# A change to a kernel

A Trainium2 kernel in raw Bass. Each change is traced through the code before it is run; then its result is given, and at the end why.

## The inputs

From the reference program:

~~~python
D_MODEL = 1024
BATCH = 1
SEQ = 256
DEPTH = 1
NORM_EPS = 1e-6
GDN_HEADS = 4
GDN_HEAD_DIM = 128
GDN_WIDTH = GDN_HEADS * GDN_HEAD_DIM
GDN_CONV = 4
GDN_CHUNK = 64
NSA_HEADS = 8
NSA_KV_GROUPS = 2
NSA_GROUP_HEADS = NSA_HEADS // NSA_KV_GROUPS
NSA_HEAD_DIM = 64
NSA_WIDTH = NSA_HEADS * NSA_HEAD_DIM
NSA_KV_WIDTH = NSA_KV_GROUPS * NSA_HEAD_DIM
CMP_BLOCK = 32
CMP_STRIDE = 16
CMP_HIDDEN = 128
SEL_BLOCK = 64
SEL_COUNT = 16
WINDOW = 512
Q_BLOCK = 128
ROPE_THETA = 500000.0
ROPE_DIM = NSA_HEAD_DIM // 4
FORCED_SCORE = 1000.0
NEG_INF = -1e30
FFN_HIDDEN = -(-8 * D_MODEL // (3 * 256)) * 256
IN_SIZES = (3 * GDN_WIDTH, GDN_WIDTH, GDN_HEADS, GDN_HEADS,
            NSA_WIDTH, NSA_KV_WIDTH, NSA_KV_WIDTH, NSA_KV_WIDTH, NSA_KV_WIDTH, NSA_KV_WIDTH, NSA_KV_WIDTH,
            3 * NSA_HEADS, D_MODEL, D_MODEL)
IN_WIDTH = 4 * GDN_WIDTH + 2 * GDN_HEADS + NSA_WIDTH + 6 * NSA_KV_WIDTH + 3 * NSA_HEADS + 2 * D_MODEL
D_MIX = D_MODEL
HEAD_DIM = 64
TOP_K = 2
def setup_inputs(seed=0):
    out = dict(first_inputs(seed))
    for name, value in second_inputs(seed + 1).items():
        if name != "x":
            out[name + "_2"] = value
    return out
def setup_inputs(seed=0):
    import zlib
    import numpy as np
    out = dict(_drawn_inputs(seed))
    spreads = {}
    factors = {'cmp_pos_k': 8.0,
     'cmp_pos_v': 5.399,
     'f_b_in_2': 2.828,
     'f_freq_2': 3.152,
     'norm2_g_2': 3.166,
     'b_group_2': 5.32,
     'b_router_2': 6.145,
     'final_g_2': 2.954}
    for name, (base, spread) in spreads.items():
        noise = np.random.default_rng([zlib.crc32(name.encode()), seed]).standard_normal(out[name].shape)
        drawn = base * np.exp(spread * noise) if base else spread * noise
        out[name] = jnp.asarray(drawn.astype(out[name].dtype))
    for name, factor in factors.items():
        out[name] = (out[name] * factor).astype(out[name].dtype)
    return out
~~~

## The kernel

This version passes the check below. Parts that the changes do not touch are left out, as marked.

~~~python
from contextlib import ExitStack
import concourse.bass as bass
from concourse import mybir
F32 = mybir.dt.float32
I32 = mybir.dt.int32
ALU = mybir.AluOpType
ACT = mybir.ActivationFunctionType
AX_X = mybir.AxisListType.X
P = 128
T = 256
NB = T // P
D = 1024
KT = D // P
# ... lines 14 to 30 left out
NHT = DH2 // P
# ... lines 32 to 39 left out
BANK = 512
# ... lines 41 to 53 left out
C_FB = C_FBIAS + NHT
# ... lines 55 to 70 left out
SHARED = {
# ... lines 72 to 90 left out
    "mix_tensor": [("four_projected", 2), ("scale_wide", 1), ("four1_made", 4), ("four2_made", 1), ("fo_summed", 1), ("z_turned", 2),
# ... lines 92 to 94 left out
    "mix_vector": [("scale_spread", 1), ("z_ready", 1), ("fo_mean", 1), ("fo_normed", 1), ("prod_ready", 1), ("y_hy_ready", 1), ("hy_mean", 2),
# ... lines 96 to 100 left out
PLACE = {stage: (name, sum(n for _, n in stages[:i])) for name, stages in SHARED.items() for i, (stage, _) in enumerate(stages)}
def since(stage, n):
    return PLACE.get(stage, (stage, 0))[1] + n
# ... lines 104 to 116 left out
def two_layer_program(nc, dram, dump=None):
    with ExitStack() as ctx:
        sig = Signals(nc, ctx)
# ... lines 120 to 189 left out
        turned = lambda q, part: sum(b + 1 for b, _, _ in JOBS[:q]) + part
# ... lines 191 to 200 left out
        K_LO, K_HI = slice(0, KT // 2), slice(KT // 2, KT)
# ... lines 202 to 223 left out
        h_block = lambda k, b: hT[:, (K_LO, K_HI)[k], TOK[b]]
        def in_block(c, k, h):
            return ring[:, c % 4, :].rearrange("p (k n) -> p k n", n=BANK)[:, (K_LO, K_HI)[k], h * 256:(h + 1) * 256]
# ... lines 227 to 262 left out
        zT = m_unit[1].rearrange("p (c t) -> p c t", t=T)
# ... lines 264 to 274 left out
        y_fo = silu_z.rearrange("p b n -> p (b n)").rearrange("p (c t) -> p c t", t=T)
# ... lines 276 to 329 left out
        def item_steps(pe):
# ... lines 331 to 338 left out
            def turn(bank, part):
                for c in range(2):
                    m = pe.transpose(ps[:, bank, c * P:(c + 1) * P], part[:, c * P:(c + 1) * P], ident)
# ... lines 342 to 344 left out
            def gate_up(w, tiles=range(KT)):
                for k in tiles:
# ... lines 347 to 409 left out
        stream = [("w_in", n) for n in range(11)] + [("cmp", 0), ("branch", 0), ("branch", 1), ("w_out", 0), ("w_out", 1)]
        where = {what: (n % 4, n // 4 + 1) for n, what in enumerate(stream)}
        def arrived(eng, what):
            slot, use = where[what]
            eng.wait_ge(sig(f"slot{slot}_loaded"), 16 * use)
            return ring[:, slot, :]
        def wait_used(eng, what):
            kind, i = what
            name, n = {"w_in": ("qkv_projected", 2) if i < 1 else ("block_made", 7 * i) if i < 6 else ("projected", 2 * (i - 6) + 2), "cmp": ("hid_made", 1),
                       "branch": ("branch_made", 2 * i + 2), "w_out": ("w_out_made", i + 3)}[kind]
            eng.wait_ge(sig(name), since(name, n))
        @block.sync
        def _(sp):
            sp.dma_start(x[:, 0, :], dram["x"][:, 0, :]).then_inc(sig("x0_loaded"), 16)
            sp.dma_start(squares[:, IDENT, :], dram["squares"][:, IDENT, :]).then_inc(sig("ident_loaded"), 16)
            sp.dma_start(cols, dram["cols"]).then_inc(sig("cols_loaded"), 16)
            sp.dma_start(x[:, 1, :], dram["x"][:, 1, :]).then_inc(sig("x1_loaded"), 16)
            for n, what in enumerate(stream):
                slot, use = where[what]
                if n >= 4:
                    wait_used(sp, stream[n - 4])
                dst = ring[:, slot, :]
                kind, i = what
                if kind == "w_in" and i == 6:
# ... lines 434 to 440 stand in the diff
                elif kind == "cmp":
                    src = dram["cmp_w1"].rearrange("p v a n -> p (v a n)")
                elif kind == "branch":
                    src = dram["w_branch"][i].rearrange("p k n -> p (k n)")
                else:
                    src = dram["w_out"][i].rearrange("p k n -> p (k n)")
                sp.dma_start(dst, src).then_inc(sig(f"slot{slot}_loaded"), 16)
                if n == 2:
                    sp.dma_start(squares[:, 1:, :], dram["squares"][:, 1:, :]).then_inc(sig("squares_loaded"), 16)
                if n == 1:
                    sp.dma_start(rows, dram["rows"]).then_inc(sig("rows_loaded"), 16)
                    sp.dma_start(rope, dram["rope"]).then_inc(sig("nsa_const_loaded"), 16)
                    sp.dma_start(vis, dram["vis"]).then_inc(sig("nsa_const_loaded"), 16)
                    sp.dma_start(cmp_w2, dram["cmp_w2"]).then_inc(sig("nsa_const_loaded"), 16)
                    sp.dma_start(filt_in, dram["filt_in"]).then_inc(sig("filter_small_loaded"), 16)
                    sp.dma_start(filt_mid, dram["filt_mid"].rearrange("p a n -> p (a n)")).then_inc(sig("filter_small_loaded"), 16)
                    sp.dma_start(w_route_wide, dram["w_route"]).then_inc(sig("mix_const_loaded"), 16)
            sp.wait_ge(sig("o_made"), N_CHUNK)
            for name, dst in (("dft_fwd", own[:, 0, :]), ("dft_par", own[:, 1, 0:2 * T]), ("decay", own[:, 4, :])):
                sp.dma_start(dst, dram[name].rearrange("p a n -> p (a n)")).then_inc(sig("filter_loaded"), 16)
            sp.dma_start(filt_out, dram["filt_out"]).then_inc(sig("filter_loaded"), 16)
            wait_used(sp, ("branch", 0))
            def load_gate_up(n):
                sp.dma_start(ring[:, n % 3, :], dram["w_gu"][n].rearrange("p k h n -> p (k h n)")).then_inc(sig(f"gu{n % 3}_loaded"), 16)
            def load_down(n):
                sp.dma_start(dn_home[n], dram["w_dn"][n].rearrange("p f n -> p (f n)")).then_inc(sig(f"dn{n // 2}_loaded"), 16)
            def load_in2(c):
                slot = IN2_SLOTS[c]
                sp.dma_start(ring[:, slot, :], dram["w_in2"][c].rearrange("p k n -> p (k n)")).then_inc(sig(f"slot{slot}_loaded"), 16)
            load_gate_up(0)
            sp.wait_ge(sig("ob_turned"), NB)
            sp.dma_start(emb, dram["emb"]).then_inc(sig("filter_small_loaded"), 16)
            wait_used(sp, ("branch", 1))
            for name, dst in (("dft_inv", own[:, 2, :]), ("dft_time", own[:, 3, :])):
                sp.dma_start(dst, dram[name].rearrange("p a n -> p (a n)")).then_inc(sig("mix_const_loaded"), 16)
# ... lines 476 to 506 left out
            for half, slot in enumerate(OUT2_SLOTS):
                sp.wait_ge(sig("last_product"), since("last_product", 7))
                sp.dma_start(ring[:, slot, :], dram["w_out2"][half].rearrange("p k n -> p (k n)")).then_inc(sig(f"slot{slot}_loaded"), 16)
            def load_part(par, expert, n, slot, signal=None):
                src = dram["w_exp"][expert].rearrange("p i n -> p (i n)")[:, n * 4096:(n + 1) * 4096] if isinstance(expert, int) \
                    else dram["w_exp"][bass.ds(expert, 1)].rearrange("e p i n -> p (e i n)")[:, n * 4096:(n + 1) * 4096]
                sp.dma_start(ring[:, slot, :], src).then_inc(sig(signal or f"item{par}_{n}_loaded"), 16)
# ... lines 514 to 520 left out
            def load_spare(n, first, end, to):
                src = dram["w_exp"][SPARE_ITEM].rearrange("p i n -> p (i n)")[:, n * 4096 + first * DE:n * 4096 + end * DE]
                sp.dma_start(to, src).then_inc(sig("spare_loaded"), 16)
            sp.wait_ge(sig("u2_projected"), 6)
            for n, slot in enumerate(FIRST_SLOTS):
# ... lines 526 to 531 left out
            gate = dram["w_exp"][EXTRA_ITEM].rearrange("p i n -> p (i n)")
# ... lines 533 to 537 left out
            down = dram["w_exp"][SPARE_ITEM].rearrange("p i n -> p (i n)")[:, 8192:12288]
# ... lines 539 to 557 left out
            last = dram["w_exp"][LAST].rearrange("p i n -> p (i n)")
# ... lines 559 to 574 left out
            for i in range(1, 3):
                at = slice((i + 1) * 1024, (i + 2) * 1024)
                sp.dma_start(ring[:, ITEM_SLOTS[1][1], at], last[:, 4096:8192][:, at]).then_inc(sig(f"last_up{i}_loaded"), 16)
            sp.wait_ge(sig("item_down_made"), N_EXP - 2)
            for i in range(2):
                sp.dma_start(ring[:, ITEM_SLOTS[1][2], i * 2048:(i + 1) * 2048], last[:, 8192 + i * 2048:8192 + (i + 1) * 2048])\
                  .then_inc(sig(f"last_down{i}_loaded"), 16)
# ... lines 582 to 584 left out
            with sp.If(n_over > 0):
                with sp.Fori(0, n_over) as i:
                    sp.wait_ge(sig("over_next"), i + 1)
                    expert = sp.value_load(table_i[0:1, bass.ds(i, 1)], min_val=0, max_val=N_EXP - 1)
                    for n, slot in enumerate(ITEM_SLOTS[0]):
                        sp.dma_start(ring[:, slot, :], dram["w_exp"][bass.ds(expert, 1)].rearrange("e p i n -> p (e i n)")[:, n * 4096:(n + 1) * 4096])\
                          .then_inc(sig("over_loaded"), 16)
            for half in range(2):
                for b, signal in ((1, "out_vector"), (0, "out_scalar")):
                    at = slice(half * BANK, (half + 1) * BANK)
                    sp.wait_ge(sig(signal), half + 1)
                    sp.dma_start(dram["out"][:, b, at], x[:, b, at]).then_inc(sig("out_stored"), 16)
            sp.wait_ge(sig("out_stored"), 16 * 2 * NB)
        @block.gpsimd
        def _(pool):
# ... lines 600 to 602 left out
            for t in (inv, invT):
                for r in DIAGONAL:
                    pool.tensor_copy(t[r].rearrange("p b h n -> p (b h) n"), spread(ident[r, r], 1, NB * H_GDN)).then_inc(sig("inverse_started"), 1)
# ... lines 606 to 609 left out
        def _(pe):
            def transposes(bank, sources, signal):
                for n, s in enumerate(sources):
                    m = pe.transpose(ps[:, bank, n * P:(n + 1) * P], s, ident)
                m.then_inc(sig(signal), 1)
# ... lines 615 to 619 left out
            def project_block(c, b):
                w = arrived(pe, ("w_in", c)).rearrange("p (k n) -> p k n", n=BANK)
                width = 288 if c == 6 else BANK
                n = 2 * (c - 6) + b
                if n >= 4:
                    pe.wait_ge(sig("projected_out"), n - 3)
# ... lines 626 to 629 left out
            def project(c):
                for b in range(NB):
                    project_block(c, b)
            def last_gate(b, bank, first, end):
                w = arrived(pe, ("w_in", 10)).rearrange("p (k n) -> p k n", n=BANK)
                for k in range(first, end):
                    m = pe.matmul(ps[:, bank, :], hT[:, k, b * P:(b + 1) * P], w[:, k, :], start=(k == 0), stop=(k == KT - 1))
                if end == KT:
                    m.then_inc(sig("projected"), 1)
            def keep_busy(widths):
                for width in widths:
                    pe.matmul(ps[:, 7, 0:width], zeros[:, 0:P], zeros[:, 0:width], start=True, stop=True)
            pe.wait_ge(sig("warm_ready"), since("warm_ready", 1))
            keep_busy((BANK, BANK, BANK))
            pe.wait_ge(sig("ident_loaded"), 16)
            for b in range(NB):
                if b:
                    keep_busy((BANK,))
                pe.wait_ge(sig(f"x{b}_loaded"), 16)
                for half in range(2):
# ... lines 650 to 669 stand in the diff
                    out = in_bank(c, bank)
                    for k in range(KT // 2):
                        lhs = left[:, k, i * P:(i + 1) * P] if c < 3 else left[:, k, :]
                        m = pe.matmul(out[:, i * P:(i + 1) * P] if c < 3 else out, lhs, right[:, k, :],
                                      start=start and i == 0 and k == 0, stop=(k == KT // 2 - 1), skip_group_check=True)
                m.then_inc(sig("block_made"), 1)
            def project_blocks(c):
                summed, copied = 4 * (c - 1), 3 * (c - 1)
                arrived(pe, ("w_in", c))
                if c < 3:
                    a, b = (lambda row, k: in_block(c, k, row)), h_block
                    left, right = in_sums[c], h_right
                else:
                    a, b = (lambda row, k: h_block(k, row)), (lambda k, col: in_block(c, k, col))
                    left, right = h_left, in_sums[c]
                if c == 1:
                    pe.wait_ge(sig("h_scaled"), since("h_scaled", 1))
                elif c == 2:
                    pe.wait_ge(sig("qkv_out"), 2)
                else:
# ... lines 690 to 721 left out
                    pe.matmul(pair(6)[:, b, h, :], beta_lhs[:, b, h, :], ident, start=True, stop=True)
            pe.wait_ge(sig("projected_out"), 2)
            gt = g_tok.rearrange("p b h -> p (b h)")
            pe.matmul(ps[:, 2, 0:8], sq(CUM), gt, start=True, stop=True)
            pe.matmul(ps[:, 2, 8:16], sq(SAME), gt, start=True, stop=True).then_inc(sig("gc_ready"), 1)
            project_block(7, 1)
            pe.wait_ge(sig("gc_read"), since("gc_read", 1))
            project(8)
            pe.wait_ge(sig("kb_ready"), since("kb_ready", 1))
            pe.wait_ge(sig("gc_out"), since("gc_out", 1))
            for b in range(NB):
                for h in range(H_GDN):
                    pe.matmul(pair(4)[:, b, h, :], kT[:, b, h, :], kbT[:, b, h, :], start=True, stop=True)
                    m = pe.matmul(pair(6)[:, b, h, :], kT[:, b, h, :], qT[:, b, h, :], start=True, stop=True)
            m.then_inc(sig("kk_ready"), 1)
            project_block(9, 0)
            for n, (src, done) in enumerate(((kT, "a_ready"), (vT, "qk_ready"))):
                pe.wait_ge(sig(done), since(done, 1))
                for b in range(NB):
                    for h in range(H_GDN):
# ... lines 742 to 750 stand in the diff
                    for s in range(2):
                        for g in range(NSA_G):
                            for b in range(NB):
                                for l2 in range(2):
                                    at = (2 * s + g) * P + b * CHUNK
                                    m = pe.matmul(ps[l2 * NSA_D:(l2 + 1) * NSA_D, 7, at:at + CHUNK], nsa[:, b, 8 + 2 * s + g, :],
                                                  ident[:, l2::2], start=True, stop=True)
                    m.then_inc(sig("pairs_made"), 1)
                    for b in range(NB):
                        transposes(4 + b, [nsa[:, b, 2 * r:2 * r + 2, :].rearrange("p h d -> p (h d)") for r in range(NSA_R)], "nq_turned")
                    transposes(6, [nsa[:, b, h:h + 2, :].rearrange("p h d -> p (h d)") for h in (12, 16) for b in range(NB)], "nk_turned")
                elif t == 1:
                    w1 = arrived(pe, ("cmp", 0)).rearrange("p (s a n) -> p s a n", s=2, a=CMP_A)
                    pe.wait_ge(sig("pairs_ready"), since("pairs_ready", 1))
                    pe.wait_ge(sig("nq_ready"), since("nq_ready", 2))
                    for i in range(CMP_A // 2):
                        for j in range(4):
                            s, a = j // 2, 2 * i + j % 2
                            m = pe.matmul(ps[32 * j:32 * (j + 1), 4, 0:P], pairs_all[:, s, a, :], w1[:, s, a, :],
                                          start=(i == 0), stop=(i == CMP_A // 2 - 1))
# ... lines 771 to 817 left out
                    for g in range(NSA_G):
                        gp = slice(g * NSA_D, (g + 1) * NSA_D)
                        m = pe.matmul(ps[:, 4 + g, rr * nk:(rr + 1) * nk], nqT[gp, 2 * half + rr, b * P:(b + 1) * P],
                                      nkT[gp, kind, 0:nk], start=True, stop=True)
                m.then_inc(sig("scores_made"), 1)
            def job_turn(q):
                b = JOBS[q][0]
                pe.wait_ge(sig("probs_ready"), q + 1)
                if q:
                    pe.wait_ge(sig("o_job_out"), q)
                else:
                    pe.wait_ge(sig("projected_out"), 9)
                for part in range(b + 1):
                    transposes(6 + part, [probs[q % 2][:, n * P:(n + 1) * P] for n in range(4 * part, 4 * part + 4)], "probs_turned")
            def job_output(q):
                b, kind, half = JOBS[q]
                for h in range(4):
                    if h in (0, 2):
                        pe.wait_ge(sig("probsT_ready"), turned(q, 1 + (h // 2) * b))
                    for kb in range(b + 1):
                        m = pe.matmul(ps[:, 6 + h // 2, (h % 2) * NSA_D:(h % 2 + 1) * NSA_D], probsT[:, h * (b + 1) + kb, :],
# ... lines 839 to 844 stand in the diff
                    last_gate(0, 6, *GATE_STEPS[n])
                for b in range(NB):
                    pe.wait_ge(sig("off_ready"), NB * n + b + 1)
                    if n:
                        pe.wait_ge(sig("inverse_ready"), NB * (n - 1) + b + 1)
                    for h in range(H_GDN):
# ... lines 851 to 857 stand in the diff
                        for r in DIAGONAL:
                            if n < N_LEVEL - 1:
                                pe.matmul(diag(2, b)[r, h, :], invT[r, b, h, :], mid[r, b, h, :], start=True, stop=True)
                            m = pe.matmul(diag(0, b)[r, h, :], mid[r, b, h, :], invT[r, b, h, :], start=True, stop=True)
                    m.then_inc(sig("step_made"), 1)
                attention_step(2 * n + 1)
            for b in range(NB):
                pe.wait_ge(sig("inverse_ready"), NB * (N_LEVEL - 1) + b + 1)
                for h in range(H_GDN):
                    for r in DIAGONAL:
                        m = pe.matmul(pair(0)[r, b, h, :], invT[r, b, h, :], vb[r, b, h, :], start=True, stop=True)
                m.then_inc(sig("uw_made"), 1)
            for b in range(NB):
                for h in range(H_GDN):
                    for n, r in enumerate(DIAGONAL):
                        m = pe.matmul(by_half(n)[:, b, h, :], kbg[r, b, h, :], invT[r, b, h, :], start=True, stop=True)
            m.then_inc(sig("uw_made"), 1)
            attention_step(2 * N_LEVEL)
            heads = range(H_GDN)
            for c in range(N_CHUNK):
                b, r = c // 2, slice(CHUNK * (c % 2), CHUNK * (c % 2) + CHUNK)
                if c:
                    attention_step(2 * N_LEVEL + 2 * c)
# ... lines 881 to 900 left out
                attention_step(2 * N_LEVEL + 2 * c + 1)
            pe.wait_ge(sig("o_copied"), since("o_copied", 1))
            for t, steps in zip(range(2 * N_LEVEL + 2 * N_CHUNK, OUTPUTS_TURNED), ((0, 1), (1, 5), (5, 6), (6, KT))):
                attention_step(t)
# ... lines 905 to 917 left out
            attention_step(OUTPUTS_TURNED)
# ... lines 919 to 921 left out
            attention_step(OUTPUTS_TURNED + 1)
# ... lines 923 to 926 left out
            pe.wait_ge(sig("projected_out"), 11)
# ... lines 928 to 974 left out
            for ct in range(NHT):
                m = pe.matmul(ps[:, 3, ct:ct + 1], kern_abs[:, 0, 0, ct * P:(ct + 1) * P], cols[:, C_ONE:C_ONE + 1], start=True, stop=True)
# ... lines 977 to 999 left out
            def gate_up(n):
                w, s, done = gu_weights(n), gu_sums(n), 3 * (n - 1)
                main, p2, p5, p3 = (made_half(n, j) for j in range(4))
                pe.wait_ge(sig(f"gu{n % 3}_loaded"), 16 * (n // 3 + 1))
# ... lines 1004 to 1007 left out
                product(main, w[:, K_LO, 0, :], hT[:, K_LO, TOK[0]], True)
# ... lines 1009 to 1021 left out
            def down(n, order):
# ... lines 1023 to 1025 left out
                pe.wait_ge(sig(f"dn{n // 2}_loaded"), 32 if n < N_FC - 1 else 16)
# ... lines 1027 to 1038 left out
            for n in range(N_FC - 1):
                down(n, (2, 3, 4, 5, 1, 6, 7))
            down(N_FC - 1, (1, 6, 7, 5, 2, 3, 4))
            def mix_weights(slot):
                pe.wait_ge(sig(f"slot{slot}_loaded"), 16 * (len(stream) // 4 + 1 if slot < 4 else 1))
            pe.wait_ge(sig("filter_loaded"), 64)
            pe.wait_ge(sig("low_banks_read"), since("low_banks_read", 1))
            pe.wait_ge(sig("kern_split"), since("kern_split", 1))
            for b in range(NB):
                for i in range(2):
                    m = pe.matmul(ps[:, 2 * b + i, :], dft_par[:, b, i * P:(i + 1) * P], kern[:, i, b, :], start=True, stop=True)
            m.then_inc(sig("kernF_made"), 1)
            for b in range(NB):
                pe.wait_ge(sig("x3_step"), b + 1)
                for half in range(2):
                    transposes(4 + 2 * b + half, [x[:, b, (4 * half + n) * P:(4 * half + n + 1) * P] for n in range(4)], "x3_turned")
            def project_fourier():
                mix_weights(IN2_SLOTS[3])
                w = ring[:, IN2_SLOTS[3], :].rearrange("p (k n) -> p k n", n=BANK)
                for b in range(NB):
                    pe.wait_ge(sig("h3_ready"), since("h3_ready", 2 * b + 2))
# ... lines 1060 to 1065 stand in the diff
                mix_weights(slot)
                w = ring[:, slot, :].rearrange("p (k n) -> p k n", n=BANK)
                if n in (2, 3):
                    pe.wait_ge(sig("four_ready"), since("four_ready", n - 1))
# ... lines 1070 to 1075 stand in the diff
                                      start=(k == 0), stop=(k == KT - 1))
                m.then_inc(sig("u2_projected"), 1)
            def project_mixed(banks, tiles, src, first, last):
                for b, half in banks:
                    mix_weights(OUT2_SLOTS[half])
                    w = ring[:, OUT2_SLOTS[half], :].rearrange("p (k n) -> p k n", n=BANK)
                    for k in tiles:
                        m = pe.matmul(ps[:, 4 + 2 * b + half, :], src[:, k % NHT, b * P:(b + 1) * P], w[:, k, :],
                                      start=first and k == tiles[0], stop=last and k == tiles[-1], skip_group_check=True)
                return m
            project_fourier()
            pe.wait_ge(sig("kernF_ready"), since("kernF_ready", 1))
            pe.wait_ge(sig("scale_spread"), since("scale_spread", 1))
            for b in range(NB):
                m = pe.matmul(ps[:, 3, b * P:(b + 1) * P], spread_scale[:, b, :], ident, start=True, stop=True)
            m.then_inc(sig("scale_wide"), 1)
            project_hyena(0)
            project_hyena(1)
            pe.wait_ge(sig("mix_const_loaded"), 48)
            pe.wait_ge(sig("four_ready"), since("four_ready", NB))
            pe.wait_ge(sig("scale_ready"), since("scale_ready", 1))
            for ct in range(NHT):
                for b in range(NB):
                    m = pe.matmul(ps[:, ct, :], u_four[:, b, ct * P:(ct + 1) * P], dft_time[:, b, :], start=(b == 0), stop=(b == NB - 1))
                m.then_inc(sig("four1_made"), 1)
            project_hyena(2)
            project_hyena(3)
            pe.wait_ge(sig("four1_ready"), since("four1_ready", NHT))
            for ct in range(NHT):
                at = ps[:, ct // 2, (ct % 2) * T:(ct % 2 + 1) * T]
                pe.matmul(at, sq(DFT_C), four1[:, ct, 0:T], start=True, stop=False)
                m = pe.matmul(at, sq(DFT_S), four1[:, ct, T:2 * T], start=False, stop=True)
            m.then_inc(sig("four2_made"), 1)
            project_hyena(4)
            pe.wait_ge(sig("fo_squared"), since("fo_squared", 1))
            for half in range(2):
# ... lines 1112 to 1121 stand in the diff
                for b in range(NB):
                    m = pe.matmul(ps[:, f, :], dft_fwd[:, b, f * P:(f + 1) * P], z_tok[:, b, :], start=(b == 0), stop=(b == NB - 1))
# ... lines 1124 to 1136 stand in the diff
                m = pe.matmul(ps[:, 2 + half, :], sq(SAME), y_sq_hy[:, half * BANK:(half + 1) * BANK], start=True, stop=True)
            m.then_inc(sig("hy_summed"), 1)
            project_mixed([(1, 1)], range(NHT, KT), y_fo, True, False).then_inc(sig("y_fo_used"), 1)
            every = [(b, half) for b in range(NB) for half in range(2)]
            for k in range(2):
                pe.wait_ge(sig("hy_normed"), since("hy_normed", k + 1))
                project_mixed(every, range(k, k + 1), y_hy, False, False)
            pe.wait_ge(sig("hy_normed"), since("hy_normed", 4))
            for half, b in SIDES:
                project_mixed([(b, half)], range(2, 4), y_hy, False, True).then_inc(sig("out2_made"), 1)
            for n, (half, b) in enumerate(SIDES):
                    pe.wait_ge(sig("x4_summed"), n + 1)
                    transposes(2 * half + b, [x[:, b, (4 * half + n) * P:(4 * half + n + 1) * P] for n in range(4)], "x4_turned")
            for b in range(NB):
                for half in range(2):
                    if b == 0:
                        pe.wait_ge(sig("h4_scalar"), half + 1)
                    else:
                        pe.wait_ge(sig("h4_ready"), since("h4_ready", half + 1))
                    for k in range(4 * half, 4 * half + 4):
# ... lines 1157 to 1187 left out
            def item(par, n, tiles, gu_loaded, down_slot, down_loaded, first=False):
# ... lines 1189 to 1191 left out
                item_gate_up(tiles).then_inc(sig("item_gu_made"), 1)
# ... lines 1193 to 1220 left out
            def last_item(par, n):
# ... lines 1222 to 1224 left out
                for i, tiles in enumerate((range(4), range(4, 6), range(6, KT))):
                    pe.wait_ge(sig(f"last_up{i}_loaded"), 16)
                    m = item_gate_up(w, tiles)
# ... lines 1228 to 1235 left out
                for i in range(2):
                    pe.wait_ge(sig(f"last_down{i}_loaded"), 16)
# ... lines 1238 to 1276 left out
        def _(act):
# ... lines 1278 to 1281 left out
            for b in range(NB):
                act.wait_ge(sig(f"x{b}_loaded"), 16)
# ... lines 1284 to 1289 left out
            for c in IN_BLOCKS:
                for j, after in enumerate((1, 3, 5)):
# ... lines 1292 to 1306 left out
            for b in range(NB):
# ... lines 1308 to 1310 left out
                act.activation(ctl[:, b, 28:32], ps[:, 2 + b, 284:288], ACT.Copy).then_inc(sig("projected_out"), 1)
# ... lines 1312 to 1319 left out
            def merge_gates(first, end):
                for n in range(first, end):
                    branch, half, b = (n - 8) // 4, (n - 8) // 2 % 2, n % 2
                    columns_out(n, merge[:, b, branch, half * BANK:(half + 1) * BANK], ACT.Sigmoid).then_inc(sig("projected_out"), 1)
# ... lines 1324 to 1330 left out
            def attention_step(t):
                if t == 0:
                    for b in range(NB):
                        act.wait_ge(sig("nq_turned"), since("nq_turned", b + 1))
                        act.activation(nqT[:, :, b * P:(b + 1) * P], ps[:, 4 + b, :].rearrange("p (r t) -> p r t", t=P), ACT.Copy)\
                           .then_inc(sig("nq_ready"), 1)
                    act.wait_ge(sig("nk_turned"), since("nk_turned", 1))
                    act.activation(nkT.rearrange("p s t -> p (s t)"), ps[:, 6, :], ACT.Copy).then_inc(sig("nk_ready"), 1)
                elif t == 1:
                    act.wait_ge(sig("hid_made"), since("hid_made", 1))
                    act.activation(hid_part, ps[:, 4, 0:P], ACT.Copy).then_inc(sig("hid_ready"), 1)
                elif t == 2:
                    act.wait_ge(sig("hid_zeroed"), since("hid_zeroed", 1))
                    act.wait_ge(sig("hid_made"), since("hid_made", 2))
                    act.activation(hid[:, :, :, 0:N_CMP], ps[:, 5, 0:2 * NSA_G * N_CMP].rearrange("p (s g n) -> p s g n", s=2, n=N_CMP),
                                   ACT.Silu).then_inc(sig("hid_ready"), 1)
                elif t == 5:
                    act.wait_ge(sig("s_cmp_ready"), 1)
                    act.activation(p_cmp, p_cmp, ACT.Exp, scale=float(NSA_D) ** -0.5).then_inc(sig("exp_cmp_ready"), 1)
                elif t == 6:
                    act.wait_ge(sig("p_cmp_turned"), 1)
                    act.activation(p_cmpT.rearrange("p b t -> p (b t)"), ps[:, 7, 0:256], ACT.Copy).then_inc(sig("p_cmpT_ready"), 1)
                elif t == 9:
                    job_exp(0)
                elif t >= FIRST_TURN and (t - FIRST_TURN) % 2 == 0:
                    q = (t - FIRST_TURN) // 2
                    for part in range(JOBS[q][0] + 1):
                        act.wait_ge(sig("probs_turned"), turned(q, part + 1))
                        act.activation(probsT[:, 4 * part:4 * part + 4, :], ps[:, 6 + part, :].rearrange("p (h n) -> p h n", n=P), ACT.Copy)\
                           .then_inc(sig("probsT_ready"), 1)
                    if q + 1 < N_JOB:
                        job_exp(q + 1)
# ... lines 1363 to 1370 left out
            for n in range(N_LEVEL):
# ... lines 1372 to 1374 left out
                if n == 4:
                    act.wait_ge(sig("projected"), since("projected", 9))
                    act.activation(merge[:, 0, 1, BANK:], ps[:, 6, :], ACT.Copy).then_inc(sig("projected_out"), 1)
                attention_step(2 * n)
                attention_step(2 * n + 1)
# ... lines 1380 to 1384 left out
            for n, r in enumerate(DIAGONAL):
                act.activation(wT[:, :, :, r], by_half(n), ACT.Copy).then_inc(sig("uw_ready"), 1)
            for t in range(2 * N_LEVEL, 2 * (N_LEVEL + N_CHUNK)):
                attention_step(t)
# ... lines 1389 to 1392 left out
            attention_step(2 * (N_LEVEL + N_CHUNK))
            root(o_ss, "o_mean", 1, "o_root")
            for t in range(2 * (N_LEVEL + N_CHUNK) + 1, OUTPUTS_TURNED):
                attention_step(t)
            act.wait_ge(sig("o_turned"), 1)
            act.activation(oaT.rearrange("p h (b t) -> p b h t", b=NB), pair(0), ACT.Copy).then_inc(sig("oa_ready"), 1)
            for t in range(OUTPUTS_TURNED, FILL_STEPS):
                attention_step(t)
            act.wait_ge(sig("projected_out"), 9)
            act.activation(merge[:, 0, 1, BANK:], merge[:, 0, 1, BANK:], ACT.Sigmoid).then_inc(sig("projected_out"), 1)
            act.wait_ge(sig("projected"), since("projected", 10))
            act.activation(merge[:, 1, 1, BANK:], ps[:, 3, :], ACT.Sigmoid).then_inc(sig("projected_out"), 1)
# ... lines 1405 to 1435 left out
            for n in range(1, N_FC):
                made, summed = 7 * (n - 1), 2 * (n - 1)
                for j, after in enumerate((1, 3, 5)):
# ... lines 1439 to 1464 left out
            for ct in range(NHT):
                act.wait_ge(sig("four1_made"), since("four1_made", ct + 1))
                act.activation(four1[:, ct, :], ps[:, ct, :], ACT.Copy).then_inc(sig("four1_ready"), 1)
            act.wait_ge(sig("four2_made"), since("four2_made", 1))
            act.activation(y_fo, ps[:, 0:2, :].rearrange("p b (c t) -> p (b c) t", t=T), ACT.Copy).then_inc(sig("y_fo_ready"), 1)
            act.wait_ge(sig("y_fo_ready"), since("y_fo_ready", 1))
            act.activation(y_sq_fo, y_fo.rearrange("p c t -> p (c t)"), ACT.Square).then_inc(sig("fo_squared"), 1)
            act.wait_ge(sig("fo_mean"), since("fo_mean", 1))
            act.activation(root_fo, root_fo, ACT.Sqrt).then_inc(sig("fo_root"), 1)
            for b in range(NB):
                act.wait_ge(sig("z_turned"), since("z_turned", b + 1))
                act.activation(z_tok[:, b, :], ps[:, 4 + b, :], ACT.Copy).then_inc(sig("z_tok_ready"), 1)
            for n, f in enumerate((0, 2, 1, 3)):
# ... lines 1478 to 1481 left out
            for n in range(2):
                part = root_hy[:, n * BANK:(n + 1) * BANK]
                act.wait_ge(sig("hy_mean"), since("hy_mean", n + 1))
                act.activation(part, part, ACT.Sqrt).then_inc(sig("hy_root"), 1)
# ... lines 1486 to 1549 left out
            for half in range(2):
                part = x[:, 0, half * BANK:(half + 1) * BANK]
                act.activation(part, part, ACT.Copy, scale=stat[:, 0:1]).then_inc(sig("out_scalar"), 1)
        @block.vector
        def _(dve):
# ... lines 1555 to 1596 left out
            def weight_sums(c, j):
                if j == 0:
                    arrived(dve, ("w_in", c))
# ... lines 1600 to 1612 left out
            arrived(dve, ("w_in", 1))
# ... lines 1614 to 1631 left out
            def conv_step(group, k):
                for ct in range(4 * group, 4 * group + 4):
                    tap = cols[:, C_CONV + k * CT + ct:C_CONV + k * CT + ct + 1]
                    src = raw[:, ct, k:k + T]
                    if k == 0:
                        ins = dve.tensor_scalar(convT[:, ct, :], src, tap, None, ALU.mult)
                    else:
                        ins = dve.scalar_tensor_tensor(convT[:, ct, :], src, tap, convT[:, ct, :], ALU.mult, ALU.add)
# ... lines 1640 to 1644 left out
            for c in IN_BLOCKS:
# ... lines 1646 to 1652 left out
                one, two, three = (as_home(c, part) for part in in_part)
# ... lines 1654 to 1684 left out
            dve.wait_ge(sig("projected_out"), 2)
# ... lines 1686 to 1711 left out
            dve.wait_ge(sig("projected_out"), 2)
# ... lines 1713 to 1745 left out
            dve.wait_ge(sig("inverse_started"), 4)
# ... lines 1747 to 1750 left out
            def attention_step(t):
# ... lines 1752 to 1836 left out
            for n in range(N_LEVEL):
                attention_step(2 * n)
# ... lines 1839 to 1850 left out
                attention_step(2 * n + 1)
            dve.wait_ge(sig("uw_ready"), 1)
            dve.tensor_copy(vnew[0:CHUNK, 0], uu[0:CHUNK, 0]).then_inc(sig("vnew_ready"), 1)
            attention_step(2 * N_LEVEL)
            for c in range(N_CHUNK):
                b, r = c // 2, slice(CHUNK * (c % 2), CHUNK * (c % 2) + CHUNK)
                if c:
                    attention_step(2 * N_LEVEL + 2 * c)
# ... lines 1859 to 1876 left out
                attention_step(2 * N_LEVEL + 2 * c + 1)
            attention_step(2 * (N_LEVEL + N_CHUNK))
# ... lines 1879 to 1884 left out
            attention_step(2 * (N_LEVEL + N_CHUNK) + 1)
# ... lines 1886 to 1888 left out
            for t in range(2 * (N_LEVEL + N_CHUNK) + 2, FILL_STEPS):
                attention_step(t)
# ... lines 1891 to 1906 left out
            for n in range(3):
# ... lines 1908 to 1912 left out
                for part in (TWO_PI_HI, TWO_PI_MID, TWO_PI_LO):
                    link(dve.scalar_tensor_tensor(arg, turns_, -part, arg, ALU.mult, ALU.add))
# ... lines 1915 to 1940 left out
            dve.reciprocal(filt_norm, ps[:, 3, 0:NHT])
            def gate_sums(n, j):
                w, s = gu_weights(n), gu_sums(n)
                gate_lo, gate_hi, up_lo, up_hi = w[:, K_LO, 0, :], w[:, K_HI, 0, :], w[:, K_LO, 1, :], w[:, K_HI, 1, :]
                if j == 0:
                    dve.wait_ge(sig(f"gu{n % 3}_loaded"), 16 * (n // 3 + 1))
# ... lines 1947 to 1965 left out
            h = lambda k, b: hT[:, (K_LO, K_HI)[k], TOK[b]]
# ... lines 1967 to 1970 left out
            def down_sums(n, j):
                w, ws, g, gs = dn_weights(n), dn_sums(n), gated[n], gated_sums(n)
                if j == 0:
                    dve.wait_ge(sig(f"dn{n // 2}_loaded"), 32 if n < N_FC - 1 else 16)
# ... lines 1975 to 2079 left out
            def hyena_out(n):
                pr = HYENA_PAIRS[n]
                dve.wait_ge(sig("u2_projected"), n + 1)
                dve.tensor_tensor(u2[:, 2 * pr:2 * pr + 2, 1:T + 1], ps[:, hyena_bank(n), :].rearrange("p (c t) -> p c t", t=T),
                                  spread(wide_scale, 1, 2), ALU.mult).then_inc(sig("u2_out"), 1)
            def short_conv(first, n):
                for k in range(3):
                    for ct in range(first, first + n):
                        tap = cols[:, C_CONV2 + k * CT + ct:C_CONV2 + k * CT + ct + 1]
                        if k == 0:
                            ins = dve.tensor_scalar(conv2[:, ct, :], u2[:, ct, 0:T], tap, cols[:, C_CONVB2 + ct:C_CONVB2 + ct + 1],
                                                    ALU.mult, ALU.add)
                        else:
                            ins = dve.scalar_tensor_tensor(conv2[:, ct, :], u2[:, ct, k:k + T], tap, conv2[:, ct, :], ALU.mult, ALU.add)
                    link(ins)
            def head_norms(y, part, gains):
                link(dve.reciprocal(part, part))
                for ct in range(y.shape[1]):
                    ins = dve.scalar_tensor_tensor(y[:, ct, :], y[:, ct, :], cols[:, gains + ct:gains + ct + 1], part[:, ct * T:(ct + 1) * T],
# ... lines 2099 to 2105 left out
            dve.wait_ge(sig("u2_out"), 2)
            short_conv(NHT, NHT)
            hyena_out(2)
            hyena_out(3)
            dve.wait_ge(sig("u2_out"), 4)
            short_conv(2 * NHT, NHT)
            dve.tensor_tensor(zT, zT, conv2[:, 2 * NHT:3 * NHT, :], ALU.mult).then_inc(sig("z_ready"), 1)
# ... lines 2113 to 2116 left out
            head_norms(y_fo, root_fo, C_MIXG + NHT).then_inc(sig("fo_normed"), 1)
            hyena_out(5)
            dve.wait_ge(sig("z_turned"), since("z_turned", 2))
            for ct in range(NHT):
                ins = dve.tensor_scalar(zT[:, ct, :], zT[:, ct, :], cols[:, C_FBIAS + ct:C_FBIAS + ct + 1], None, ALU.mult)
# ... lines 2122 to 2135 left out
            dve.wait_ge(sig("u2_out"), 6)
            short_conv(0, NHT)
            dve.wait_ge(sig("conv_made"), since("conv_made", 1))
            for ct in range(NHT):
                ins = dve.scalar_tensor_tensor(y_hy[:, ct, :], ps[:, ct // 2, (ct % 2) * T:(ct % 2 + 1) * T], filt_norm[:, ct:ct + 1],
                                               zT[:, ct, :], ALU.mult, ALU.add)
            link(ins)
            dve.tensor_tensor(y_hy, y_hy, conv2[:, 0:NHT, :], ALU.mult).then_inc(sig("y_hy_ready"), 1)
            dve.wait_ge(sig("hy_summed"), since("hy_summed", 1))
            for n in range(2):
                part = root_hy[:, n * BANK:(n + 1) * BANK]
                dve.tensor_scalar(part, ps[:, 2 + n, :], 1.0 / NSA_D, EPS, ALU.mult, ALU.add).then_inc(sig("hy_mean"), 1)
            for ct in range(NHT):
                dve.wait_ge(sig("hy_root"), since("hy_root", ct // 2 + 1))
                head_norms(y_hy[:, ct:ct + 1], root_hy[:, ct * T:(ct + 1) * T], C_MIXG + ct).then_inc(sig("hy_normed"), 1)
            dve.wait_ge(sig("x3_ready"), NB)
            for n, (half, b) in enumerate(SIDES):
# ... lines 2153 to 2325 left out
            for half in range(2):
                part = x[:, 1, half * BANK:(half + 1) * BANK]
                dve.tensor_scalar(part, part, stat[:, 1:2], None, ALU.mult).then_inc(sig("out_vector"), 1)
# ... lines 2329 to 2387 left out
def _layout(np, x):
    f = lambda n: np.asarray(x[n], np.float32)
    feat = lambda v: v.reshape(-1, P).T
    tiles = lambda w: w.reshape(w.shape[0] // P, P, w.shape[1]).transpose(1, 0, 2)
    w = f("w_in")[0]
# ... lines 2393 to 2397 left out
    out = {"w_in": cols.reshape(KT, P, -1, BANK).transpose(2, 1, 0, 3)}
# ... lines 2399 to 2401 left out
    out["w_branch"] = np.stack([tiles(f("w_branch_gdn")[0]), tiles(f("w_branch_nsa")[0])])
# ... lines 2403 to 2412 left out
    to = np.arange(2 * n_blocks)[None]
# ... lines 2414 to 2430 left out
    out["w_route"] = np.concatenate([tiles(router).reshape(P, -1), np.zeros((P, 64 - N_GRP - N_EXP), np.float32)], 1)
# ... lines 2432 to 2436 left out
def kernel(**inputs):
# ... lines 2438 to 2442 left out
    dram = {k: nc.dram_tensor(k, a.shape, F32, kind="ExternalInput").ap() for k, a in arrays.items()}
    dram["out"] = nc.dram_tensor("out", (P, NB, D), F32, kind="ExternalOutput").ap()
    two_layer_program(nc, dram)
    r = run(nc, [arrays], core_ids=[0])
    return r.results[0]["out"].transpose(1, 0, 2).reshape(1, T, D)
~~~

## The check

Each version is built for the chip and then run in the instruction-level simulator with its race detector on. The run must end, and the outputs must be finite and agree with the reference within bounds. A version can fail by a data race, a semaphore race, a deadlock, NaN or inf, wrong values, a read of memory that it has not written, or a refusal by the build. The simulator fills memory that was never written with NaN and refuses most reads of bytes that still belong to an earlier tile.

## Change 1, to the kernel above

~~~diff
--- before.py
+++ after.py
@@ -434,7 +434,9 @@
                     dst = dst.rearrange("p (k n) -> p k n", n=BANK)[:, :, 0:288]
                     src = dram["w_in"][i][:, :, 0:288]
                 elif n == 0:
-                    sp.dma_start(dst[:, 0:2048], dram["w_in"][0][:, K_LO].rearrange("p k n -> p (k n)")).then_inc(sig("w_in0_loaded"), 16)
+                    for q in range(2):
+                        sp.dma_start(dst[:, q * 1024:(q + 1) * 1024], dram["w_in"][0][:, 2 * q:2 * q + 2].rearrange("p k n -> p (k n)"))\
+                          .then_inc(sig("w_in0_loaded"), 16)
                     dst, src = dst[:, 2048:], dram["w_in"][0][:, K_HI].rearrange("p k n -> p (k n)")
                 elif kind == "w_in":
                     src = dram["w_in"][i].rearrange("p k n -> p (k n)")
@@ -650,20 +652,21 @@
                     transposes(2 * b + half, [x[:, b, (4 * half + n) * P:(4 * half + n + 1) * P] for n in range(4)], "x_turned")
             keep_busy((T,))
             pe.wait_ge(sig("h_ready"), since("h_ready", 4))
-            pe.wait_ge(sig("w_in0_loaded"), 16)
             w = ring[:, 0, :].rearrange("p (k n) -> p k n", n=BANK)
-            for part in range(2):
-                if part:
+            for part, tiles in enumerate((range(0, 2), range(2, 4), range(4, KT))):
+                if part < 2:
+                    pe.wait_ge(sig("w_in0_loaded"), 16 * part + 16)
+                else:
                     pe.wait_ge(sig("x_spread"), since("x_spread", 1))
                     for b in range(NB):
                         m = pe.matmul(ps[:, 6, b * P:(b + 1) * P], x_spread[:, b, :], ident, start=True, stop=True)
                     m.then_inc(sig("x_widened"), 1)
                     arrived(pe, ("w_in", 0))
                 for ct in range(4):
-                    for k in range(4 * part, 4 * part + 4):
+                    for k in tiles:
                         m = pe.matmul(ps[:, 4 + ct // 2, (ct % 2) * T:(ct % 2 + 1) * T], w[:, k, ct * P:(ct + 1) * P], h_raw[:, k, :],
                                       start=(k == 0 and ct % 2 == 0), stop=(k == KT - 1), skip_group_check=True)
-                    if part and ct % 2:
+                    if part == 2 and ct % 2:
                         m.then_inc(sig("qkv_projected"), 1)
             def block_product(c, bank, left, right, start):
                 for i in range(2 if c < 3 else 1):
@@ -742,9 +745,7 @@
                         m = pe.transpose(pair(4 + 2 * n)[:, b, h, :], src[:, b, h, :], ident)
                 m.then_inc(sig("kv_turned"), 1)
             project_block(9, 1)
-            pe.wait_ge(sig("projected_out"), 8)
             pe.wait_ge(sig("kd_ready"), since("kd_ready", 1))
-            pe.wait_ge(sig("inverse_started"), 4)
             def attention_step(t):
                 if t == 0:
                     pe.wait_ge(sig("roped"), since("roped", 1))
@@ -839,6 +840,9 @@
                                       nsa[:, kb, 14 + 4 * kind + h // 2, :], start=(kb == 0), stop=(kb == b))
                 m.then_inc(sig("o_job_made"), 1)
             GATE_STEPS = {2: (0, 3), 3: (3, 6), 4: (6, KT)}
+            attention_step(0)
+            pe.wait_ge(sig("projected_out"), 8)
+            pe.wait_ge(sig("inverse_started"), 4)
             for n in range(N_LEVEL):
                 if n in GATE_STEPS:
                     pe.wait_ge(sig("nk_ready"), since("nk_ready", 1))
@@ -851,7 +855,8 @@
                         for r in DIAGONAL:
                             m = pe.matmul(diag(0, b)[r, h, :], off_of(n)[r, b, h, :], inv[r, b, h, :], start=True, stop=True)
                     m.then_inc(sig("mid_made" if n else "step_made"), 1)
-                attention_step(2 * n)
+                if n:
+                    attention_step(2 * n)
                 for b in range(NB if n else 0):
                     pe.wait_ge(sig("mid_ready"), NB * (n - 1) + b + 1)
                     for h in range(H_GDN):
@@ -1060,6 +1065,11 @@
                     for k in range(KT):
                         m = pe.matmul(ps[:, 4 + b, :], hT[:, k, b * P:(b + 1) * P], w[:, k, :], start=(k == 0), stop=(k == KT - 1))
                     m.then_inc(sig("four_projected"), 1)
+            def turn_z():
+                pe.wait_ge(sig("z_ready"), since("z_ready", 1))
+                pe.wait_ge(sig("u2_out"), 4)
+                for b in range(NB):
+                    transposes(4 + b, [zT[:, ct, b * P:(b + 1) * P] for ct in range(NHT)], "z_turned")
             def project_hyena(n):
                 pr = HYENA_PAIRS[n]
                 slot = IN2_SLOTS[pr // 2]
@@ -1070,6 +1080,8 @@
                 if n >= 4:
                     pe.wait_ge(sig("u2_out"), n - 3)
                 for i in range(2):
+                    if n == 5 and i:
+                        turn_z()
                     ct = 2 * pr + i
                     for k in range(KT):
                         m = pe.matmul(ps[:, hyena_bank(n), i * T:(i + 1) * T], w[:, k, (ct % 4) * P:(ct % 4 + 1) * P], hT[:, k, :],
@@ -1112,10 +1124,6 @@
                 m = pe.matmul(ps[:, 2 + half, :], sq(SAME), y_sq_fo[:, half * BANK:(half + 1) * BANK], start=True, stop=True)
             m.then_inc(sig("fo_summed"), 1)
             project_hyena(5)
-            pe.wait_ge(sig("z_ready"), since("z_ready", 1))
-            pe.wait_ge(sig("u2_out"), 4)
-            for b in range(NB):
-                transposes(4 + b, [zT[:, ct, b * P:(b + 1) * P] for ct in range(NHT)], "z_turned")
             pe.wait_ge(sig("z_tok_ready"), since("z_tok_ready", NB))
             pe.wait_ge(sig("fo_mean"), since("fo_mean", 1))
             for f in (0, 2, 1, 3):
@@ -1124,13 +1132,15 @@
                 m.then_inc(sig("zF_made"), 1)
             pe.wait_ge(sig("u2_out"), 6)
             pe.wait_ge(sig("fo_normed"), since("fo_normed", 1))
-            project_mixed([(0, 0), (0, 1)], range(NHT, KT), y_fo, True, False)
+            project_mixed([(0, 0)], range(NHT, KT), y_fo, True, False)
+            project_mixed([(0, 1)], range(NHT, KT)[:3], y_fo, True, False)
             pe.wait_ge(sig("prod_ready"), since("prod_ready", 1))
             for ct in range(NHT):
                 for f in range(4):
                     m = pe.matmul(ps[:, ct // 2, (ct % 2) * T:(ct % 2 + 1) * T], prodF[:, f, ct * P:(ct + 1) * P],
                                   dft_inv[:, f, :], start=(f == 0), stop=(f == 3))
             m.then_inc(sig("conv_made"), 1)
+            project_mixed([(0, 1)], range(NHT, KT)[3:], y_fo, False, False)
             project_mixed([(1, 0)], range(NHT, KT), y_fo, True, False)
             pe.wait_ge(sig("hy_squared"), since("hy_squared", 1))
             for half in range(2):
~~~

### Trace

1. The diff, in order.
- SP: the load of ring slot 0 columns 0..2047 becomes two DMAs, columns 0..1023 and 1024..2047. Each adds 16 to `w_in0_loaded`.
- PE first projection: parts become tiles 0-1, 2-3 and 4-7, with waits on `w_in0_loaded` of 16 and then 32, into banks 4 and 5. `x_widened` (bank 6) moves to part 2.
- PE: the waits `projected_out` 8 and `inverse_started` 4 move below a hoisted `attention_step(0)`, which uses banks 7, 4, 5, 6. The level loop calls `attention_step(2 * n)` only for n > 0.
- PE: the z transposes (banks 4, 5) become `turn_z()`, called inside `project_hyena(5)` before i = 1.
- PE: `project_mixed` for (0, 1), bank 5, splits into tiles 4-6 before `prod_ready` and the convolution, and tile 7 after it.

2. Shapes of the split load. `dram["w_in"][0]` is [P, 8, 512]. For q = 0, `2 * q:2 * q + 2` is tiles 0-1, 1024 columns, into `dst[:, 0:1024]`. For q = 1, tiles 2-3 go into columns 1024..2047. The remaining `dst[:, 2048:]` takes `K_HI`, tiles 4-7, on `slot0_loaded`. All 4096 columns are covered once, and the shapes match.

3. Semaphore values of the split load. SP issues q = 0 and q = 1 back to back: no wait lies between them. PE runs part 0 with `pe.wait_ge(sig("w_in0_loaded"), 16 * part + 16)` = 16, and part 1 with 32. Does 16 imply that tiles 0-1 have landed? The Trainium skill on DMA (why a DMA increments its semaphore by 16) says the 16 is a sum of +1 writes from up to 16 SDMA engines that finish independently, and that two DMAs in flight sharing a semaphore let the later one's engine completions fill the count of the earlier. Both transfers span 128 partitions, so k = 16 each. A concrete case: 15 engines have finished q = 0 and one of those has finished q = 1 as well, so the sum is 16 while one engine's eight partitions of tiles 0-1 are still in flight. The wait passes.

4. Could another line on PE order it? Before this wait PE takes `warm_ready`, `ident_loaded`, `x0_loaded`, `x1_loaded` and `h_ready` 4. The x1 DMA is issued before the weight DMAs, and its completion says nothing of them. `h_ready` concerns the norm of x. The next wait that would cover everything is 32, taken only after part 0's matmuls have read `w[:, k, ...]` for k = 0, 1. Being issued from one queue does not help either: the same page says completion is not FIFO per issuing engine. The wait of 16 can therefore be met by different increments, and nothing closes this.

5. Are other multi-DMA semaphores in the code used alike? `mix_const_loaded` is waited at 48 and `filter_loaded` at 64, totals over their DMAs. The final pieces of the last item use one semaphore each, `last_up{i}_loaded` and `last_down{i}_loaded`. The old form had one DMA and a wait of 16. The new partial wait is of a different kind.

6. Part 1 waits 32, the full sum of both loads, so tiles 2-3 are sound. Part 2 widens x and waits `slot0_loaded` 16 through `arrived`. `start` fires at k = 0 with even ct, once per bank, and `qkv_projected` rises on part 2 for ct 1 and 3, two increments as before. Accumulation is unchanged.

7. Hoisted `attention_step(0)`. It comes after `kd_ready` and waits `roped`. Which reads of banks 4-7 does `kd_ready` cover? Its producer is left out, as is the bank map of the projections, so the removal of `projected_out` 8 ahead of it cannot be settled fully. ACT and DVE both run their step 0 in the n = 0 trip, and DVE's `attention_step(0)` precedes its step copies. PE signalling `pairs_made`, `nq_turned` and `nk_turned` earlier makes no cycle in the printed lines. The two moved waits still precede the n = 0 `diag(0, b)` writes.

8. `turn_z()`. `z_ready` comes from DVE after `hyena_out(3)`, needing `u2_projected` 4, already signalled by PE. `u2_out` 4 is reached there too, so no loop through `hyena_out(5)` exists. The transposes go to banks 4 and 5; `hyena_bank(5)` is not printed, yet its wait `u2_out` n - 3 = 2 points at reuse of the second bank of the cycle, while banks 4, 5 needed `u2_out` 4. No conflict is shown. ACT copies z after `fo_root`, whose source `fo_summed` was issued earlier.

9. Split mix. (0, 1) has `start` at k = 4 in bank 5, then k = 5, 6, and later k = 7 with first False, so it adds. The convolution writes banks 0 and 1 only, leaving bank 5's bits alone. `y_fo` is still live, since `y_fo_used` follows after (1, 1). The sum holds every tile once.

10. Weighing. The later moves show no printed fault. The first problem met is at the start of PE's projection: a wait of 16 on a semaphore that two unordered in-flight DMAs raise. The missed load would also be a data hazard, but its root is the ambiguous wait, which a race detector should name as a semaphore race. The forecast is a semaphore race on `w_in0_loaded`.

Verdict before the run: it fails with a semaphore race (chance of passing: 6 in 100).

### Result

The version failed with a semaphore race.

~~~text
SemaphoreRace: PE (I-364) waits for semaphore $104 w_in0_loaded >= 16, which can be met by SP (I-56) (incremented it to 16) and also by SP (I-57) (incremented it to 32): on hardware the wait may pass after either.
~~~

## Trying a fix

Steps 3 and 4 found this fault: I-56 and I-57 are SP's q = 0 and q = 1 loads, and PE's I-364 is the part 0 wait for 16 on `w_in0_loaded`. Each load needs its own count; `out_stored`, idle until the end, spares a new semaphore.

~~~diff
--- before.py
+++ after.py
@@ -437,5 +437,5 @@
                     for q in range(2):
                         sp.dma_start(dst[:, q * 1024:(q + 1) * 1024], dram["w_in"][0][:, 2 * q:2 * q + 2].rearrange("p k n -> p (k n)"))\
-                          .then_inc(sig("w_in0_loaded"), 16)
+                          .then_inc(sig(("w_in0_loaded", "out_stored")[q]), 16)
                     dst, src = dst[:, 2048:], dram["w_in"][0][:, K_HI].rearrange("p k n -> p (k n)")
                 elif kind == "w_in":
@@ -597,5 +597,5 @@
                     sp.wait_ge(sig(signal), half + 1)
                     sp.dma_start(dram["out"][:, b, at], x[:, b, at]).then_inc(sig("out_stored"), 16)
-            sp.wait_ge(sig("out_stored"), 16 * 2 * NB)
+            sp.wait_ge(sig("out_stored"), 16 * (2 * NB + 1))
         @block.gpsimd
         def _(pool):
@@ -656,5 +656,5 @@
             for part, tiles in enumerate((range(0, 2), range(2, 4), range(4, KT))):
                 if part < 2:
-                    pe.wait_ge(sig("w_in0_loaded"), 16 * part + 16)
+                    pe.wait_ge(sig(("w_in0_loaded", "out_stored")[part]), 16)
                 else:
                     pe.wait_ge(sig("x_spread"), since("x_spread", 1))
~~~

Part 0 waits for the only load on `w_in0_loaded`. Part 1 waits for 16 on `out_stored`; the four output stores follow `out_vector` or `out_scalar`, which depend on this projection, so their increments come after the wait. The final count becomes 80, the sum of five DMAs. The risks are a left-out use of either semaphore and a bank hazard from the hoisted `attention_step(0)` or the moved transposes; the printed waits make those unlikely. Chance of passing: 83 in 100.

The patched version passed the check.

The run confirms that separate semaphores clear the message and that no further fault shows in the simulator; the patched version was not run on a chip. The patch cures the fault, with no added order and no overlap given up. `out_stored` now carries a load as well, so its name misleads. Its being "idle until the end", and the output stores depending on this projection, rest partly on left-out lines. The hoisted step and moved transposes were not tested alone.

## Why change 1 failed

The rule is in the message and in the Trainium skill's DMA page: two DMAs in flight that share a semaphore can together fill a count below their full sum. An increment outside that count is safe only if it is ordered after the wait or after the counted increments. A chip could compute with stale weights: the page reports stale partitions seen on trn2 from such sharing. Before the change, one DMA on `w_in0_loaded` made 16 the full sum.

The trace in hindsight. The forecast was right. Step 3 decided it, and step 4 found no other PE wait that covers tiles 0 and 1. Recounting confirms the two totals in step 5: three DMAs give `mix_const_loaded` 48 and four give `filter_loaded` 64. The waits on `nsa_const_loaded` and `filter_small_loaded`, which three DMAs each raise, are left out, so step 5 does not settle how those are used. Step 9's bank 5, with tiles 4 to 6 and then 7, also holds.

Step 7 left open whether removing `projected_out` 8 before `attention_step(0)` is safe, because the producer of `kd_ready` is not printed; step 8 likewise lacked `hyena_bank(5)`. Step 4's account of `h_ready` also rests on left-out lines. The patched version keeps both moves and passed, so the simulator reports no fault there.

To carry over. When one DMA is split so that a consumer can start early, check whether the pieces in flight share a semaphore and whether any wait takes less than their full sum. Such a partial wait does not show that the first piece has landed, even when one queue issues both.
